# A change to a kernel

A Trainium2 kernel in Tile for eight cores. Each change is traced through the code before it is run; then its result is given, and at the end why.

## The inputs

From the reference program:

~~~python
D_MODEL = 1024
BATCH = 1
SEQ = 256
DEPTH = 1
POOL_WINDOWS = (2, 4, 8, 16)
POOL_GROUPS = 4
POOL_GC = 64
POOL_W = POOL_GROUPS * POOL_GC
M_HEADS = 4
M_DH = 64
M_W = M_HEADS * M_DH
M_CONV = 4
M_CHUNK = 128
A_HEADS = 8
A_DH = 64
A_W = A_HEADS * A_DH
MOBA_BLOCK = 256
MOBA_TOPK = 3
Q_BLOCK = 128
MIX_W = POOL_W + M_W + A_W
OFF_MQK = POOL_W
OFF_MV = OFF_MQK + 2 * M_W
OFF_MO = OFF_MV + M_W
OFF_MI = OFF_MO + M_W
OFF_MF = OFF_MI + M_HEADS
OFF_A = OFF_MF + M_HEADS
IN_W = OFF_A + 3 * A_W
D_FF = 2816
FFN_CONV = 3
EPS = 1e-6
kernel_name = 'hybrid_pool_mlstm_moba_convffn'
_drawn_inputs = setup_float32
def setup_float32(seed: int = 0) -> dict:
    key = jax.random.key(0)
    ks = jax.random.split(key, 18)
    nrm = jax.random.normal
    f32 = jnp.float32
    return {
        'x': nrm(ks[0], (BATCH, SEQ, D_MODEL), f32),
        'ln1_g': 1.0 + 0.02 * nrm(ks[1], (DEPTH, D_MODEL), f32),
        'w_in': nrm(ks[2], (DEPTH, D_MODEL, IN_W), f32) * D_MODEL ** -0.5,
        'pool_w': nrm(ks[3], (DEPTH, POOL_GROUPS, POOL_GC, POOL_GC), f32) * POOL_GC ** -0.5,
        'pool_scale': 1.0 + 0.1 * nrm(ks[4], (DEPTH, POOL_W), f32),
        'm_conv': nrm(ks[5], (DEPTH, M_CONV, 2 * M_W), f32) * M_CONV ** -0.5,
        'm_b_i': 0.1 * nrm(ks[6], (DEPTH, M_HEADS), f32),
        'm_b_f': jnp.linspace(3.0, 6.0, M_HEADS, dtype=f32)[None, :] + 0.01 * nrm(ks[7], (DEPTH, M_HEADS), f32),
        'm_norm_g': 1.0 + 0.02 * nrm(ks[8], (DEPTH, M_W), f32),
        'a_q_g': 1.0 + 0.02 * nrm(ks[9], (DEPTH, A_DH), f32),
        'a_k_g': 1.0 + 0.02 * nrm(ks[10], (DEPTH, A_DH), f32),
        'w_out': nrm(ks[11], (DEPTH, MIX_W, D_MODEL), f32) * MIX_W ** -0.5,
        'ln2_g': 1.0 + 0.02 * nrm(ks[12], (DEPTH, D_MODEL), f32),
        'w_up': nrm(ks[13], (DEPTH, D_MODEL, 2 * D_FF), f32) * D_MODEL ** -0.5,
        'ffn_conv': nrm(ks[14], (DEPTH, FFN_CONV, 2 * D_FF), f32) * FFN_CONV ** -0.5,
        'w_down': nrm(ks[15], (DEPTH, D_FF, D_MODEL), f32) * D_FF ** -0.5,
    }
def setup_float32(seed=0):
    import zlib
    import numpy as np
    out = dict(_drawn_inputs(seed))
    spreads = {}
    factors = {'ln1_g': 3.854,
     'm_b_i': 195.212,
     'm_norm_g': 29.081,
     'a_q_g': 8.0,
     'a_k_g': 8.0,
     'ln2_g': 4.284}
    for name, (base, spread) in spreads.items():
        noise = np.random.default_rng([zlib.crc32(name.encode()), seed]).standard_normal(out[name].shape)
        drawn = base * np.exp(spread * noise) if base else spread * noise
        out[name] = __import__('jax').numpy.asarray(drawn.astype(out[name].dtype))
    for name, factor in factors.items():
        out[name] = (out[name] * factor).astype(out[name].dtype)
    return out
def setup_inputs():
    return {k: jnp.asarray(v).astype(jnp.bfloat16) for k, v in setup_float32(0).items()}
~~~

## The kernel

This version passes the check below.

~~~python
import numpy as np
import ml_dtypes
import concourse.bass as bass
from concourse import mybir
dt = mybir.dt
F32, BF, F32R = dt.float32, dt.bfloat16, dt.float32r
AF = mybir.ActivationFunctionType
OP = mybir.AluOpType
AX = mybir.AxisListType
ALL = ("core_a", "core_b", "hbm")
EPS = 1e-6
NEG = -1e30
WARM1, WARM2, WARM3 = 4, 3, 5
GROUPS = [list(range(8))]
def input_shard_spec():
    return {"w_out": (None, None, ALL), "w_down": (None, ALL, None)}
def _consts():
    i = np.arange(128)
    ident = np.eye(128)
    upper = (i[:, None] <= i[None, :]).astype(np.float32)
    mask_e = np.where(i[:, None] <= i[None, :], 0.0, NEG)
    mask_l = np.where(i[None, :] <= i[:, None], 0.0, NEG)
    return np.concatenate([ident, -upper, -mask_e, mask_l], axis=1).astype(ml_dtypes.bfloat16)
def _pool_mats():
    out = np.zeros((4, 128, 384), np.float32)
    for g, w in enumerate((2, 4, 8, 16)):
        a = np.zeros((256, 256), np.float32)
        for t in range(256):
            lo = max(t + 1 - w, 0)
            a[t, lo:t + 1] = 1.0 / (t + 1 - lo)
            a[t, t] -= 1.0
        out[g, :, 0:256] = a[:, 0:128].T
        out[g, :, 256:384] = a[128:256, 128:256].T
    return out.reshape(512, 384).astype(ml_dtypes.bfloat16)
def kernel(tc, ins, outs):
    nc = tc.nc
    with tc.sbuf_pool(name="sb", bufs=1) as sb, tc.psum_pool(name="ps", bufs=1) as ps:
        with tc.manual_schedule():
            _emit(nc, tc, sb, ps, ins, outs[0])
def _emit(nc, tc, sb, ps, ins, out):
    x, w_in, w_up = ins["x"][0], ins["w_in"][0], ins["w_up"][0]
    cb_dram = nc.inline_tensor(_consts(), name="cb_const")
    pm_dram = nc.inline_tensor(_pool_mats(), name="pm_const")
    V, A, T, G = nc.vector, nc.scalar, nc.tensor, nc.gpsimd
    def S(shape, dtype, name):
        return sb.tile(shape, dtype, name=name)
    def P(shape, dtype, name, bank):
        return ps.tile(shape, dtype, name=name, tag="b%d" % bank)
    mix_all = [S([128, 8, 128], BF, "mix_all%d" % t) for t in range(2)]
    x1_all = [S([128, 8, 128], BF, "x1_all%d" % t) for t in range(2)]
    ssq_all = [S([128, 8, 1], F32, "ssq_all%d" % t) for t in range(2)]
    a2a_in = [S([128, 8, 128], BF, "a2a_in%d" % t) for t in range(2)]
    fin = [S([128, 8, 128], BF, "fin%d" % t) for t in range(2)]
    xs = S([128, 2, 1024], BF, "xs")
    cb = S([128, 512], BF, "cb")
    rowa = S([8, 128], BF, "rowa")
    rowb = S([6, 128], BF, "rowb")
    rowc = S([3, 128], BF, "rowc")
    frow = S([64, 352], BF, "frow")
    wg = S([128, 8, 8], BF, "wg")
    wqk = S([128, 8, 128], BF, "wqk")
    wm = S([128, 8, 128], BF, "wm")
    wv = S([128, 8, 224], BF, "wv")
    b8 = S([128, 8], BF, "b8")
    pw = S([64, 32], BF, "pw")
    pm = S([128, 384], BF, "pm")
    xo = S([128, 2, 128], BF, "xo")
    V.memset(rowb[:], 0.0)
    V.memset(rowc[:], 0.0)
    nc.sync.dma_start(out=xs[:, 0], in_=x[0:128, :])
    nc.sync.dma_start(out=cb[:, 0:128], in_=cb_dram[:, 0:128])
    nc.sync.dma_start(out=xs[:, 1], in_=x[128:256, :])
    A.preload_act_table_set("natural_log_exp_and_others")
    ap = A.partition_id()
    ah = ap // 2
    A.dma_start(out=wm[:, :, 0:64], in_=w_in[:, bass.ds(ah * 64 + 256, 64)].rearrange("(k p) d -> p k d", p=128))
    A.dma_start(out=wm[:, :, 64:128], in_=w_in[:, bass.ds(ah * 64 + 512, 64)].rearrange("(k p) d -> p k d", p=128))
    nc.sync.dma_start(out=wg[:], in_=w_in[:, 1280:1288].rearrange("(k p) d -> p k d", p=128))
    sp = nc.sync.partition_id()
    sh = sp // 2
    def wload(dst, off, n):
        nc.sync.dma_start(out=dst, in_=w_in[:, bass.ds(off, n)].rearrange("(k p) d -> p k d", p=128))
    nc.sync.dma_start(out=rowb[0:4, :].rearrange("j (a d) -> j a d", a=2),
                      in_=ins["m_conv"][0].rearrange("j (a d) -> j a d", a=2)[:, :, bass.ds(sh * 64, 64)])
    wload(wqk[:, :, 0:64], sp * 64 + 1288, 64)
    wload(wqk[:, :, 64:128], sp * 64 + 1800, 64)
    wload(wv[:, :, 64:128], sh * 64 + 768, 64)
    wload(wv[:, :, 0:64], sp * 64 + 2312, 64)
    wload(wv[:, :, 128:192], sh * 64, 64)
    wload(wv[:, :, 192:224], sp * 32 + 1024, 32)
    G.dma_start(out=rowa[:], in_=ins["ln1_g"][0].rearrange("(k p) -> k p", p=128))
    G.dma_start(out=cb[:, 128:512], in_=cb_dram[:, 128:512])
    G.dma_start(out=rowb[4:5, 0:64], in_=ins["a_q_g"][:, :])
    G.dma_start(out=rowb[5:6, 0:64], in_=ins["a_k_g"][:, :])
    G.dma_start(out=b8[:, 0:4], in_=ins["m_b_i"][:, :].to_broadcast([128, 4]))
    G.dma_start(out=b8[:, 4:8], in_=ins["m_b_f"][:, :].to_broadcast([128, 4]))
    G.memset(frow[:], 0.0)
    gp = G.partition_id()
    gh = gp // 2
    fc = ins["ffn_conv"][0]
    G.dma_start(out=frow[0:3, :], in_=fc[:, bass.ds(gp * 352, 352)])
    G.dma_start(out=frow[32:35, :], in_=fc[:, bass.ds(gp * 352 + 2816, 352)])
    G.dma_start(out=rowc[0:1, 0:32], in_=ins["pool_scale"][:, bass.ds(gp * 32, 32)])
    G.dma_start(out=rowc[1:2, 0:32], in_=ins["m_norm_g"][:, bass.ds(gp * 32, 32)])
    G.dma_start(out=rowc[2:3, :], in_=ins["ln2_g"][:, bass.ds(gp * 128, 128)])
    G.dma_start(out=pm[:], in_=pm_dram[bass.ds(gh * 128, 128), :])
    G.dma_start(out=pw[:], in_=ins["pool_w"][0].rearrange("g c d -> (g c) d")[bass.ds(gh * 64, 64), bass.ds((gp % 2) * 32, 32)])
    G.dma_start(out=xo[:], in_=x[:, bass.ds(gp * 128, 128)].rearrange("(t p) d -> p t d", p=128))
    wo = S([128, 8, 128], BF, "wo")
    wod = ins["w_out"][0]
    nc.sync.dma_start(out=wo[0:64], in_=wod[512:1024].rearrange("(r p) d -> p r d", p=64))
    nc.sync.dma_start(out=wo[64:96], in_=wod[0:256].rearrange("(r p) d -> p r d", p=32))
    nc.sync.dma_start(out=wo[96:128], in_=wod[256:512].rearrange("(r p) d -> p r d", p=32))
    wu = S([128, 8, 2, 352], BF, "wu")
    for a in range(2):
        nc.sync.dma_start(out=wu[:, :, a, :], in_=w_up[:, bass.ds(sp * 352 + 2816 * a, 352)].rearrange("(k p) d -> p k d", p=128))
    wd = S([128, 3, 1024], BF, "wd")
    nc.sync.dma_start(out=wd[:, 0:2], in_=ins["w_down"][0][0:256].rearrange("(k p) d -> p k d", p=128))
    nc.sync.dma_start(out=wd[0:96, 2], in_=ins["w_down"][0][256:352])
    ones_b = S([128, 512], BF, "ones_b")
    nones = S([128, 128], F32, "nones")
    zpad = S([128, 259], BF, "zpad")
    vz = S([128, 2, 193], BF, "vz")
    zer = S([128, 128], F32, "zer")
    epsc = S([128, 1], F32, "epsc")
    us = S([128, 3, 2, 258], BF, "us")
    V.memset(ones_b[:], 1.0)
    V.memset(nones[:], -1.0)
    V.memset(zpad[:, 0:3], 0.0)
    V.memset(vz[:, :, 128:129], 1.0)
    V.memset(zer[:], 0.0)
    V.memset(us[:, :, :, 0:2], 0.0)
    V.memset(epsc[:], EPS)
    lneps = S([128, 1], F32, "lneps")
    V.memset(lneps[:], float(np.log(EPS)))
    vp = V.partition_id()
    vh = vp // 2
    vo = (vp % 2) * 32
    dmy = P([128, 512], F32, "dmy", 7)
    def dummy(n, w=512):
        for _ in range(n):
            T.matmul(dmy[:, 0:w], ones_b[:, 0:128], ones_b[:, 0:w], start=True, stop=True)
    I_b, mE, mL = cb[:, 0:128], cb[:, 256:384], cb[:, 384:512]
    cf = S([128, 256], F32, "cf")
    I_f, nU_f = cf[:, 0:128], cf[:, 128:256]
    def rsqrt(dst, src, scale=1.0, bias=0.0):
        A.activation(dst, src, AF.Ln, scale=scale, bias=bias)
        A.activation(dst, dst, AF.Exp, scale=-0.5)
    cc_cm = tc.collective(replica_groups=GROUPS, shared_outs=[b[:] for b in mix_all + x1_all + ssq_all + a2a_in + fin], sems=10)
    cc = cc_cm.__enter__()
    s_mix, s_x1, s_a2a, s_fin, s_ssq = [cc.sems[2 * i:2 * i + 2] for i in range(5)]
    dummy(4)
    ssx = S([128, 2], F32, "ssx")
    junk = S([128, 1024], BF, "junk")
    junk2 = S([128, 2], F32, "junk2")
    pxT = [P([128, 4, 128], BF, "pxT%d" % i, (0, 1, 2, 6)[i]) for i in range(4)]
    pxT4 = P([128, 2, 128], BF, "pxT4", 4)
    xT = S([128, 2, 8, 128], BF, "xT")
    cola = S([128, 8], F32, "cola")
    colb = S([128, 6], F32, "colb")
    colc = S([128, 3], F32, "colc")
    fcol = S([128, 3, 64], F32, "fcol")
    Ir = S([128, 128], F32R, "Ir")
    ptra = P([128, 8], BF, "ptra", 5)
    V.tensor_copy(cf[:, 0:128], cb[:, 0:128])
    V.tensor_copy(Ir[:], cb[:, 0:128])
    for t in range(2):
        for k in range(8):
            dst = pxT4[:, k - 6] if t == 1 and k >= 6 else pxT[2 * t + k // 4][:, k % 4]
            T.transpose(dst, xs[:, t, k * 128:k * 128 + 128], I_b)
            if t == 0 and k == 3:
                T.transpose(ptra[:], rowa[:], I_b[0:8, 0:8])
                V.tensor_copy(cola[:], ptra[:])
        A.activation(junk[:], xs[:, t], AF.Square, accum_out=ssx[:, t:t + 1])
        for h in range(2):
            n = 2 if t == 1 and h == 1 else 4
            V.tensor_tensor(xT[:, t, 4 * h:4 * h + n], pxT[2 * t + h][:, 0:n],
                            cola[:, 4 * h:4 * h + n].unsqueeze(2).to_broadcast([128, n, 128]), OP.mult)
    r = S([128, 2], F32R, "r")
    A.activation(junk2[:], ssx[:], AF.Ln, scale=1.0 / 1024, bias=epsc[:])
    A.activation(xT[:, 1, 6], pxT4[:, 0], AF.Copy, scale=cola[:, 6:7])
    A.activation(xT[:, 1, 7], pxT4[:, 1], AF.Copy, scale=cola[:, 7:8])
    A.activation(r[:], junk2[:], AF.Exp, scale=-0.5)
    ptrb = P([128, 6], BF, "ptrb", 5)
    T.transpose(ptrb[:], rowb[:], I_b[0:6, 0:6])
    V.tensor_copy(colb[:], ptrb[:])
    diag = S([128, 4, 128], BF, "diag")
    for j in range(1):
        V.tensor_scalar(diag[:, j], I_b, colb[:, j:j + 1], None, OP.mult)
    pg = P([128, 2, 8], F32, "pg", 3)
    for t in range(2):
        for k in range(8):
            T.matmul(pg[:, t], xT[:, t, k], wg[:, k], start=k == 0, stop=k == 7)
    prbc = P([128, 256], F32, "prbc", 6)
    for t in range(2):
        T.matmul(prbc[:, t * 128:t * 128 + 128], r[:, t:t + 1].to_broadcast([128, 128]), Ir[:], start=True, stop=True)
    rbc = S([128, 256], F32, "rbc")
    A.copy(rbc[:], prbc[:])
    gz = S([128, 2, 2], F32, "gz")
    V.tensor_tensor(gz[:].unsqueeze(3), pg[:].rearrange("p t (a h) -> p t a h", a=2)[:, :, :, bass.ds(vh, 1)],
                    r[:].bitcast(F32).unsqueeze(2).unsqueeze(3).to_broadcast([128, 2, 2, 1]), OP.mult)
    V.tensor_copy(cf[:, 128:256], cb[:, 128:256])
    V.tensor_tensor(gz[:].unsqueeze(3), gz[:].unsqueeze(3),
                    b8[:].rearrange("p (a h) -> p a h", a=2)[:, :, bass.ds(vh, 1)].unsqueeze(1).to_broadcast([128, 2, 2, 1]), OP.add)
    gi, gf = gz[:, :, 0], gz[:, :, 1]
    for j in range(1, 2):
        V.tensor_scalar(diag[:, j], I_b, colb[:, j:j + 1], None, OP.mult)
    gqk = S([64, 1], F32, "gqk")
    V.tensor_scalar(gqk[:], colb[0:64, 4:5], colb[0:64, 5:6], 0.125, OP.mult, OP.mult)
    tl = S([128, 2], F32, "tl")
    V.scalar_tensor_tensor(tl[:], gf, -1.0, gf, OP.mult, OP.min)
    for j in range(2, 4):
        V.tensor_scalar(diag[:, j], I_b, colb[:, j:j + 1], None, OP.mult)
    A.activation(tl[:], tl[:], AF.Exp)
    A.activation(tl[:], tl[:], AF.Ln, bias=1.0)
    pzT = P([128, 256], F32, "pzT", 0)
    for k in range(8):
        T.matmul(pzT[:], wm[:, k], xT[:, :, k], start=k == 0, stop=k == 7)
    lf = S([128, 2], F32, "lf")
    V.scalar_tensor_tensor(lf[:], gf, 0.0, tl[:], OP.min, OP.subtract)
    V.tensor_tensor(zpad[:, 3:259], pzT[:], rbc[:], OP.mult)
    rf = r[:].bitcast(F32)
    epsv = S([128, 2], F32, "epsv")
    eps64 = S([128, 2], BF, "eps64")
    negr = S([128, 2], F32, "negr")
    V.tensor_scalar(epsv[:], ssx[:], EPS / 1024, EPS * EPS, OP.mult, OP.add)
    V.tensor_scalar(eps64[:], ssx[:], EPS / 16, 64 * EPS * EPS, OP.mult, OP.add)
    V.tensor_scalar(negr[:], rf, -1.0, None, OP.mult)
    pqk = P([128, 256], F32, "pqk", 2)
    pgc = P([128, 2], F32, "pgc", 3)
    for k in range(8):
        T.matmul(pqk[:], wqk[:, k], xT[:, :, k], start=k == 0, stop=k == 7)
        if k == 2:
            T.matmul(pgc[:], nU_f, lf[:], start=True, stop=False, skip_group_check=True)
            T.matmul(pgc[:, 1:2], nones[:], lf[:, 0:1], start=False, stop=True, skip_group_check=True)
    ng = S([128, 2], F32, "ng")
    acol = S([128, 2], F32, "acol")
    V.tensor_tensor(acol[:], gi, pgc[:], OP.add)
    V.tensor_copy(ng[:], pgc[:])
    pc = P([128, 256], F32, "pc", 6)
    for j in range(4):
        T.matmul(pc[:], diag[:, j], zpad[:, j:j + 256], start=j == 0, stop=j == 3)
    sqk = S([128, 256], BF, "sqk")
    A.activation(sqk[:], pqk[:], AF.Square)
    qT = S([64, 256], F32R, "qT")
    kT = S([64, 256], F32R, "kT")
    A.activation(qT[:], pqk[0:64], AF.Copy, scale=gqk[:])
    ec = S([128, 256], F32, "ec")
    A.activation(ec[:], pc[:], AF.Exp, scale=-1.0)
    pab = [P([128, 128], F32, "pab%d" % t, (5, 0)[t]) for t in range(2)]
    for t in range(2):
        T.matmul(pab[t][:], acol[:, t:t + 1].to_broadcast([128, 128]), I_f, start=True, stop=True)
    M = S([128, 256], F32, "M")
    V.tensor_tensor_scan(M[:, 0:128], zer[:], pab[0][:], 0.0, OP.max, OP.max)
    V.tensor_tensor_scan(M[:, 128:256], zer[:], pab[1][:], M[:, 127:128], OP.max, OP.max)
    fd = S([128, 18, 128], BF, "fd")
    def taps(eng, aj, ms):
        for m in ms:
            mc = 96 if m == 2 else 128
            for a, j in aj:
                eng.tensor_scalar(fd[0:mc, a * 9 + j * 3 + m, 0:mc], I_b[0:mc, 0:mc], fcol[0:mc, m, 32 * a + j:32 * a + j + 1], None, OP.mult)
    AJ = [(a, j) for a in range(2) for j in range(3)]
    pz = P([128, 2, 128], F32, "pz", 4)
    pz2 = P([128, 2, 96], F32, "pz2", 7)
    def proj(dst, lo, hi, ts):
        for t in ts:
            for k in range(8):
                T.matmul(dst[:, t], xT[:, t, k], wv[:, k, lo:hi], start=k == 0, stop=k == 7)
    psk = P([128, 260], F32, "psk", 1)
    for t in range(2):
        T.matmul(psk[64:128, t * 128:t * 128 + 128], eps64[:, t:t + 1].to_broadcast([128, 64]), I_b, start=True, stop=False)
        T.matmul(psk[64:128, t * 128:t * 128 + 128], ones_b[64:128, 0:64], sqk[64:128, t * 128:t * 128 + 128], start=False, stop=True)
    for t in range(2):
        T.matmul(psk[:, 256 + t:257 + t], sqk[0:64, t * 128:t * 128 + 128], ones_b[0:64, 0:1], start=True, stop=True)
    proj(pz, 0, 128, [0])
    pmc = P([128, 2], F32, "pmc", 3)
    for t in range(2):
        T.matmul(pmc[:, t:t + 1], M[0:1, t * 128:t * 128 + 128], nones[0:1, 0:1], start=True, stop=True)
    proj(pz, 0, 128, [1])
    pfr = P([128, 3, 64], BF, "pfr", 5)
    for m in range(3):
        mc = 96 if m == 2 else 128
        T.transpose(pfr[0:mc, m], frow[:, m * 128:m * 128 + mc], I_b[0:64, 0:64])
    ptrc = P([128, 3], BF, "ptrc", 7)
    T.transpose(ptrc[:], rowc[:], I_b[0:3, 0:3])
    rk = S([128, 256], F32, "rk")
    A.activation(ec[:], ec[:], AF.Ln, bias=1.0)
    A.activation(ec[:], ec[:], AF.Exp, scale=-1.0)
    rsqrt(rk[64:128], psk[64:128, 0:256], 1.0 / 64)
    E = S([128, 3, 128], F32, "E")
    G.tensor_scalar(E[:, 1], M[:, 128:256], acol[:, 0:1], 0.0, OP.subtract, OP.max)
    V.scalar_tensor_tensor(E[:, 0], M[:, 0:128], acol[:, 0:1], mE, OP.subtract, OP.max)
    mq = S([64, 256], BF, "mq")
    mk = S([64, 256], BF, "mk")
    V.tensor_tensor(mq[:], pc[0:64], ec[0:64], OP.mult)
    V.scalar_tensor_tensor(mk[:], pc[64:128], 0.125, ec[64:128], OP.mult, OP.mult)
    rq = S([128, 2], F32, "rq")
    V.scalar_tensor_tensor(rq[:], psk[:, 256:258], 1.0 / 64, epsv[:], OP.mult, OP.add)
    V.tensor_tensor(kT[:], pqk[64:128], rk[64:128], OP.mult)
    V.scalar_tensor_tensor(E[:, 2], M[:, 128:256], acol[:, 1:2], mE, OP.subtract, OP.max)
    nmt = S([128, 2], F32, "nmt")
    V.tensor_tensor(nmt[:], pmc[:], ng[:], OP.add)
    va = vz[:, :, 0:64]
    A.copy(fcol[:, 0:2], pfr[:, 0:2])
    A.copy(fcol[0:96, 2], pfr[0:96, 2])
    rsqrt(rq[:], rq[:])
    A.activation(E[:], E[:], AF.Exp, scale=-1.0)
    taps(G, AJ, [0])
    pqkm = P([128, 3, 128], F32, "pqkm", 0)
    T.matmul(pqkm[:, 0:2].rearrange("p a b -> p (a b)"), mk[:, 0:128], mq[:], start=True, stop=True)
    T.matmul(pqkm[:, 2], mk[:, 128:256], mq[:, 128:256], start=True, stop=True)
    pS = [P([128, 256], F32, "pS0", 6), P([128, 256], F32, "pS1", 1)]
    for t in range(2):
        n = 128 * (t + 1)
        T.matmul(pS[t][:, n - 128:n], I_b, mL, start=True, stop=False, skip_group_check=True)
        T.matmul(pS[t][:, 0:n], qT[:, t * 128:t * 128 + 128], kT[:, 0:n], start=False, stop=True, skip_group_check=True)
    proj(pz2, 128, 224, [0])
    nmax = S([128, 2], F32, "nmax")
    V.tensor_scalar(nmt[:], nmt[:], 40.0, -34.0, OP.min, OP.max)
    V.tensor_tensor(vz[:, :, 0:128], pz[:], rf.unsqueeze(2).to_broadcast([128, 2, 128]), OP.mult)
    V.tensor_reduce(nmax[:, 0:1], pS[0][:, 0:128], AX.X, OP.max, negate=True)
    W = S([128, 3, 128], BF, "W")
    V.tensor_tensor(W[:], pqkm[:], E[:], OP.mult)
    V.tensor_tensor(nmax[:, 0:1], nmax[:, 0:1], rq[:, 0:1], OP.mult)
    V.tensor_reduce(nmax[:, 1:2], pS[1][:], AX.X, OP.max, negate=True)
    pn = P([128, 2, 65], F32, "pn", 3)
    T.matmul(pn[:, 0], W[:, 0], vz[:, 0, 64:129], start=True, stop=True)
    T.matmul(pn[:, 1], W[:, 1], vz[:, 0, 64:129], start=True, stop=False)
    T.matmul(pn[:, 1], W[:, 2], vz[:, 1, 64:129], start=False, stop=True)
    proj(pz2, 128, 224, [1])
    eD = S([128, 2], F32, "eD")
    den = S([128, 2], F32, "den")
    sqn = S([128, 2, 64], F32, "sqn")
    rsum = S([128, 2], F32, "rsum")
    Pm = S([128, 2, 256], BF, "Pm")
    eo = S([128, 2, 32], F32, "eo")
    rinv = S([128, 2], F32, "rinv")
    dg = S([128, 2, 128], BF, "dg")
    nsq = S([128, 2], F32, "nsq")
    hr = S([128, 2], F32, "hr")
    dT = S([64, 256], BF, "dT")
    PT = S([128, 3, 128], BF, "PT")
    hm = S([128, 2, 32], BF, "hm")
    mixT = [S([128, 128], BF, "mixT%d" % t) for t in range(2)]
    V.tensor_tensor(nmax[:, 1:2], nmax[:, 1:2], rq[:, 1:2], OP.mult)
    psc = S([128, 1], F32, "psc")
    V.tensor_copy(colc[:], ptrc[:])
    A.activation(eD[:], nmt[:], AF.Exp, scale=2.0, bias=lneps[:])
    A.activation(Pm[:, 0, 0:128], pS[0][:, 0:128], AF.Exp, bias=nmax[:, 0:1], scale=rq[:, 0:1], accum_out=rsum[:, 0:1])
    V.tensor_copy(den[:].unsqueeze(2), pn[:, :, 64:65])
    for t in range(2):
        A.activation(sqn[:, t], pn[:, t, 0:64], AF.Square, accum_out=nsq[:, t:t + 1])
    V.reciprocal(rinv[:, 0:1], rsum[:, 0:1])
    V.scalar_tensor_tensor(den[:], den[:], EPS, den[:], OP.mult, OP.mult)
    V.tensor_scalar(dg[:, 0], I_b, rinv[:, 0:1], None, OP.mult)
    V.tensor_tensor(eD[:], den[:], eD[:], OP.max)
    A.activation(Pm[:, 1], pS[1][:], AF.Exp, bias=nmax[:, 1:2], scale=rq[:, 1:2], accum_out=rsum[:, 1:2])
    for t in range(2):
        A.activation(hr[:, t:t + 1], nsq[:, t:t + 1], AF.Ln, scale=1.0 / 64, bias=eD[:, t:t + 1])
    V.tensor_tensor(vz[:, :, 129:193], pz2[:, :, 0:64], rf.unsqueeze(2).to_broadcast([128, 2, 64]), OP.mult)
    for t in range(2):
        A.activation(eo[:, t], pz2[:, t, 64:96], AF.Exp, scale=negr[:, t:t + 1])
    A.activation(hr[:], hr[:], AF.Exp, scale=-0.5)
    A.activation(eo[:], eo[:], AF.Ln, bias=1.0)
    V.reciprocal(rinv[:, 1:2], rsum[:, 1:2])
    pPT = [P([128, 128], F32, "pPT0", 2), P([128, 2, 128], F32, "pPT1", 6)]
    T.matmul(pPT[0][:], Pm[:, 0, 0:128], dg[:, 0], start=True, stop=True)
    V.tensor_scalar(dg[:, 1], I_b, rinv[:, 1:2], None, OP.mult)
    pd = P([64, 256], F32, "pd", 0)
    T.matmul(pd[:], vz[:, 0, 129:193], pm[:, 0:256], start=True, stop=False)
    T.matmul(pd[:, 128:256], vz[:, 1, 129:193], pm[:, 256:384], start=False, stop=True)
    A.copy(PT[:, 0], pPT[0][:])
    A.activation(eo[:], eo[:], AF.Exp, scale=-1.0)
    T.matmul(pPT[1][:, 0], Pm[:, 1, 0:128], dg[:, 1], start=True, stop=True)
    T.matmul(pPT[1][:, 1], Pm[:, 1, 128:256], dg[:, 1], start=True, stop=True)
    po = [P([64, 128], F32, "po0", 5), P([64, 128], F32, "po1", 1)]
    T.matmul(po[0][:], va[:, 0], PT[:, 0], start=True, stop=True)
    A.copy(PT[:, 1:3], pPT[1][:])
    V.tensor_copy(psc[64:96], colc[0:32, 0:1])
    V.tensor_copy(psc[96:128], colc[0:32, 1:2])
    V.tensor_copy(dT[:], pd[:])
    for t in range(2):
        V.scalar_tensor_tensor(hm[:, t], pn[:, t, bass.ds(vo, 32)], hr[:, t:t + 1], eo[:, t], OP.mult, OP.mult)
    py = P([128, 256], F32, "py", 0)
    T.matmul(py[64:96], pw[:], dT[:], start=True, stop=True)
    ph = [P([128, 128], F32, "ph%d" % t, (2, 7)[t]) for t in range(2)]
    for t in range(2):
        T.matmul(ph[t][96:128], hm[:, t], I_b, start=True, stop=True)
    T.matmul(po[1][:], va[:, 0], PT[:, 1], start=True, stop=False)
    T.matmul(po[1][:], va[:, 1], PT[:, 2], start=False, stop=True)
    A.copy(mixT[0][0:64], po[0][:])
    for t in range(2):
        A.activation(mixT[t][64:96], py[64:96, t * 128:t * 128 + 128], AF.Copy, scale=psc[64:96])
        V.tensor_scalar(mixT[t][96:128], ph[t][96:128], psc[96:128], None, OP.mult)
    A.copy(mixT[1][0:64], po[1][:])
    HT = range(2)
    for t in HT:
        cc.remote_dma_broadcast_einops(mix_all[t][:], mixT[t][:], remote_sem=s_mix[t], repeat="R p f -> S p R f")
    taps(V, AJ, [1, 2])
    px1 = [P([128, 128], F32, "px1_%d" % t, 5 + t) for t in HT]
    for t in HT:
        T.matmul(px1[t][:], xo[:, t], I_b, start=True, stop=False, skip_group_check=True)
    dmy = P([128, 512], F32, "dmy3", 4)
    dummy(WARM1)
    x1g = [S([128, 128], BF, "x1g%d" % t) for t in HT]
    x1q = [S([128, 128], BF, "x1q%d" % t) for t in HT]
    x1f = S([128, 2, 128], F32, "x1f")
    pss = P([128, 2], F32, "pss", 7)
    ssq = [S([128, 1], F32, "ssq%d" % t) for t in HT]
    for t in HT:
        cc.wait_inc(s_mix[t], 16, acquire=[mix_all[t][:]])
        for k in range(8):
            T.matmul(px1[t][:], wo[:, k], mix_all[t][:, k], start=False, stop=k == 7, skip_group_check=True)
        V.tensor_scalar(x1g[t][:], px1[t][:], colc[:, 2:3], None, OP.mult)
        cc.remote_dma_broadcast_einops(x1_all[t][:], x1g[t][:], remote_sem=s_x1[t], repeat="R p f -> S p R f")
        A.activation(x1q[t][:], px1[t][:], AF.Square)
    for t in HT:
        T.matmul(pss[:, t:t + 1], x1q[t][:], ones_b[:, 0:1], start=True, stop=True)
        V.tensor_copy(ssq[t][:], pss[:, t:t + 1])
        cc.remote_dma_broadcast_einops(ssq_all[t][:], ssq[t][:], remote_sem=s_ssq[t], repeat="R p f -> S p R f")
        A.copy(x1f[:, t], px1[t][:])
    dummy(WARM2)
    act = S([128, 3, 256], BF, "act")
    sg = S([128, 3, 128], F32, "sg")
    dn = [S([128, 8, 128], BF, "dn%d" % t) for t in HT]
    res = [S([128, 128], BF, "res%d" % t) for t in HT]
    r2 = [S([128, 1], F32R, "r2_%d" % t) for t in HT]
    q2 = [S([128, 1], F32, "q2_%d" % t) for t in HT]
    r2bc = [S([128, 128], F32, "r2bc%d" % t) for t in HT]
    pu, pcv, pdn, pf = {}, {}, {}, {}
    def mcs(m):
        return 96 if m == 2 else 128
    def norm(t):
        V.tensor_reduce(q2[t][:], ssq_all[t][:].rearrange("p r t -> p t r"), AX.X, OP.add)
        A.activation(q2[t][:], q2[t][:], AF.Ln, scale=1.0 / 1024, bias=epsc[:])
        A.activation(r2[t][:], q2[t][:], AF.Exp, scale=-0.5)
    def bcast(t):
        pr2 = P([128, 128], F32, "pr2_%d" % t, 3 + 4 * t)
        T.matmul(pr2[:], r2[t][:].to_broadcast([128, 128]), Ir[:], start=True, stop=True)
        V.tensor_copy(r2bc[t][:], pr2[:])
    def up(t, m):
        pu[t, m] = P([128, 2, 128], F32, "pu%d%d" % (t, m), m)
        for a in range(2):
            for k in range(8):
                T.matmul(pu[t, m][0:mcs(m), a], wu[:, k, a, m * 128:m * 128 + mcs(m)], x1_all[t][:, k], start=k == 0, stop=k == 7)
    def scale(t, m):
        mc = mcs(m)
        V.tensor_tensor(us[0:mc, m, :, 2 + 128 * t:130 + 128 * t], pu[t, m][0:mc],
                        r2bc[t][0:mc].unsqueeze(1).to_broadcast([mc, 2, 128]), OP.mult)
    def conv(t, m):
        mc = mcs(m)
        pcv[t, m] = P([128, 2, 128], F32, "pcv%d%d" % (t, m), 3 + m % 2)
        for a in range(2):
            for j in range(3):
                T.matmul(pcv[t, m][0:mc, a], fd[0:mc, a * 9 + j * 3 + m, 0:mc], us[0:mc, m, a, 128 * t + j:128 * t + j + 128], start=j == 0, stop=j == 2)
        A.activation(sg[0:mc, m], pcv[t, m][0:mc, 0], AF.Silu)
        V.tensor_tensor(act[0:mc, m, t * 128:t * 128 + 128], sg[0:mc, m], pcv[t, m][0:mc, 1], OP.mult)
    def down(t, m):
        mc = mcs(m)
        for n in range(2):
            if m == 0:
                pdn[t, n] = P([128, 512], F32, "pdn%d%d" % (t, n), 5 + n)
            T.matmul(pdn[t, n][:], act[0:mc, m, t * 128:t * 128 + 128], wd[0:mc, m, n * 512:n * 512 + 512], start=m == 0, stop=m == 2)
    def scatter(t):
        for n in range(2):
            dst, src = dn[t][:, 4 * n:4 * n + 4], pdn[t, n][:].rearrange("p (c f) -> p c f", c=4)
            if n == 0:
                V.tensor_copy(dst, src)
            else:
                A.copy(dst, src)
        cc.remote_dma_broadcast_einops(a2a_in[t][:], dn[t][:], remote_sem=s_a2a[t], rearrange="R p S f -> S p R f")
    def total(t):
        cc.wait_inc(s_a2a[t], 16, acquire=[a2a_in[t][:]])
        for k in range(8):
            T.matmul(pf[t][:], I_b, a2a_in[t][:, k], start=False, stop=k == 7, skip_group_check=True)
        V.tensor_copy(res[t][:], pf[t][:])
        cc.remote_dma_broadcast_einops(fin[t][:], res[t][:], remote_sem=s_fin[t], repeat="R p f -> S p R f")
    def residual(t):
        pf[t] = P([128, 128], F32, "pf%d" % t, t)
        T.matmul(pf[t][:], x1f[:, t], I_f, start=True, stop=False, skip_group_check=True)
    def store(t):
        cc.wait_inc(s_fin[t], 16, acquire=[fin[t][:]])
        nc.sync.dma_start(out=out[0, t * 128:t * 128 + 128, :], in_=fin[t][:].rearrange("p r f -> p (r f)"))
    cc.wait_inc(s_x1[0], 16, acquire=[x1_all[0][:]])
    up(0, 0)
    for t in HT:
        cc.wait_inc(s_ssq[t], 16, acquire=[ssq_all[t][:]])
        norm(t)
    up(0, 1)
    bcast(0)
    cc.wait_inc(s_x1[1], 16, acquire=[x1_all[1][:]])
    A.preload_act_table_set("silu_and_others")
    scale(0, 0)
    up(0, 2)
    scale(0, 1)
    bcast(1)
    conv(0, 0)
    scale(0, 2)
    up(1, 0)
    conv(0, 1)
    scale(1, 0)
    up(1, 1)
    conv(0, 2)
    scale(1, 1)
    down(0, 0)
    up(1, 2)
    down(0, 1)
    scale(1, 2)
    down(0, 2)
    scatter(0)
    conv(1, 0)
    conv(1, 1)
    residual(0)
    residual(1)
    conv(1, 2)
    down(1, 0)
    down(1, 1)
    down(1, 2)
    scatter(1)
    total(0)
    store(0)
    dmy = P([128, 512], F32, "dmy2", 2)
    dummy(WARM3)
    total(1)
    store(1)
    cc_cm.__exit__(None, None, None)
~~~

## The check

Each version is built for the chip and then run in the instruction-level simulator with its race detector on. The run must end, and the outputs must be finite and agree with the reference within bounds. A version can fail by a data race, a semaphore race, a deadlock, NaN or inf, wrong values, a read of memory that it has not written, or a refusal by the build. The simulator fills memory that was never written with NaN and refuses most reads of bytes that still belong to an earlier tile. Tile gives a tile its slot at its first write; tiles of one tag take their slots in the order in which the code first writes them, while other ready work may be reordered; a deadlock over slots is found when the kernel is built. The race detector takes semaphore waits and drains, with what follows from them, as order. Queue order serves between TensorE's matmuls and transposes, except in the row-tile case below; on another engine it does not order a compute instruction's write after an earlier compute instruction's read, whatever the distance. It also counts as data races, when nothing orders them, two engines on one PSUM bank and 32-partition quadrant, reads included; two matmuls from different row tiles of one tiling mode into one bank and quadrant; and two Pool instructions in which different Q7 cores both read or both write the same 16 partitions, the cores being counted from each operand's start partition. A wait on an engine's compute instruction covers its earlier compute instructions. Most reads of SBUF or PSUM bytes last written under another tensor's name are refused, padding included.

## Change 1, to the kernel above

~~~diff
--- before.py
+++ after.py
@@ -62,10 +62,11 @@
     wm = S([128, 8, 128], BF, "wm")
     wv = S([128, 8, 224], BF, "wv")
     b8 = S([128, 8], BF, "b8")
-    pw = S([64, 32], BF, "pw")
+    pw = S([128, 128], BF, "pw")
     pm = S([128, 384], BF, "pm")
     xo = S([128, 2, 128], BF, "xo")
     V.memset(rowb[:], 0.0)
+    V.memset(pw[:], 0.0)
     V.memset(rowc[:], 0.0)
     nc.sync.dma_start(out=xs[:, 0], in_=x[0:128, :])
     nc.sync.dma_start(out=cb[:, 0:128], in_=cb_dram[:, 0:128])
@@ -104,7 +105,7 @@
     G.dma_start(out=rowc[1:2, 0:32], in_=ins["m_norm_g"][:, bass.ds(gp * 32, 32)])
     G.dma_start(out=rowc[2:3, :], in_=ins["ln2_g"][:, bass.ds(gp * 128, 128)])
     G.dma_start(out=pm[:], in_=pm_dram[bass.ds(gh * 128, 128), :])
-    G.dma_start(out=pw[:], in_=ins["pool_w"][0].rearrange("g c d -> (g c) d")[bass.ds(gh * 64, 64), bass.ds((gp % 2) * 32, 32)])
+    G.dma_start(out=pw[0:64, 64:96], in_=ins["pool_w"][0].rearrange("g c d -> (g c) d")[bass.ds(gh * 64, 64), bass.ds((gp % 2) * 32, 32)])
     G.dma_start(out=xo[:], in_=x[:, bass.ds(gp * 128, 128)].rearrange("(t p) d -> p t d", p=128))
     wo = S([128, 8, 128], BF, "wo")
     wod = ins["w_out"][0]
@@ -120,14 +121,23 @@
     ones_b = S([128, 512], BF, "ones_b")
     nones = S([128, 128], F32, "nones")
     zpad = S([128, 259], BF, "zpad")
-    vz = S([128, 2, 193], BF, "vz")
+    vz = S([128, 2, 384], BF, "vz")
+    hm = S([128, 2, 128], BF, "hm")
+    blk = S([128, 128], BF, "blk")
+    psc = S([128, 1], F32, "psc")
     zer = S([128, 128], F32, "zer")
     epsc = S([128, 1], F32, "epsc")
     us = S([128, 3, 2, 258], BF, "us")
     V.memset(ones_b[:], 1.0)
     V.memset(nones[:], -1.0)
     V.memset(zpad[:, 0:3], 0.0)
-    V.memset(vz[:, :, 128:129], 1.0)
+    V.memset(vz[:, :, 64:128], 0.0)
+    V.memset(vz[:, :, 192:193], 1.0)
+    V.memset(vz[:, :, 320:384], 0.0)
+    V.memset(hm[:], 0.0)
+    V.memset(blk[0:64], 0.0)
+    V.memset(blk[64:128], 1.0)
+    V.memset(psc[0:64], 1.0)
     V.memset(zer[:], 0.0)
     V.memset(us[:, :, :, 0:2], 0.0)
     V.memset(epsc[:], EPS)
@@ -237,19 +247,19 @@
     acol = S([128, 2], F32, "acol")
     V.tensor_tensor(acol[:], gi, pgc[:], OP.add)
     V.tensor_copy(ng[:], pgc[:])
-    pc = P([128, 256], F32, "pc", 6)
-    for j in range(4):
-        T.matmul(pc[:], diag[:, j], zpad[:, j:j + 256], start=j == 0, stop=j == 3)
     sqk = S([128, 256], BF, "sqk")
     A.activation(sqk[:], pqk[:], AF.Square)
     qT = S([64, 256], F32R, "qT")
     kT = S([64, 256], F32R, "kT")
     A.activation(qT[:], pqk[0:64], AF.Copy, scale=gqk[:])
     ec = S([128, 256], F32, "ec")
+    pab = [P([128, 128], F32, "pab%d" % t, (5, 0)[t]) for t in range(2)]
+    for t in range(2):
+        T.matmul(pab[t][:], acol[:, t:t + 1].to_broadcast([128, 128]), I_f, start=True, stop=True)
+    pc = P([128, 256], F32, "pc", 6)
+    for j in range(4):
+        T.matmul(pc[:], diag[:, j], zpad[:, j:j + 256], start=j == 0, stop=j == 3)
     A.activation(ec[:], pc[:], AF.Exp, scale=-1.0)
-    pab = [P([128, 128], F32, "pab%d" % t, (5, 0)[t]) for t in range(2)]
-    for t in range(2):
-        T.matmul(pab[t][:], acol[:, t:t + 1].to_broadcast([128, 128]), I_f, start=True, stop=True)
     M = S([128, 256], F32, "M")
     V.tensor_tensor_scan(M[:, 0:128], zer[:], pab[0][:], 0.0, OP.max, OP.max)
     V.tensor_tensor_scan(M[:, 128:256], zer[:], pab[1][:], M[:, 127:128], OP.max, OP.max)
@@ -268,21 +278,21 @@
                 T.matmul(dst[:, t], xT[:, t, k], wv[:, k, lo:hi], start=k == 0, stop=k == 7)
     psk = P([128, 260], F32, "psk", 1)
     for t in range(2):
-        T.matmul(psk[64:128, t * 128:t * 128 + 128], eps64[:, t:t + 1].to_broadcast([128, 64]), I_b, start=True, stop=False)
-        T.matmul(psk[64:128, t * 128:t * 128 + 128], ones_b[64:128, 0:64], sqk[64:128, t * 128:t * 128 + 128], start=False, stop=True)
+        T.matmul(psk[:, t * 128:t * 128 + 128], eps64[:, t:t + 1].to_broadcast([128, 128]), I_b, start=t == 0, stop=False, skip_group_check=True)
+    T.matmul(psk[:, 0:256], blk[:], sqk[:], start=False, stop=True, skip_group_check=True)
     for t in range(2):
         T.matmul(psk[:, 256 + t:257 + t], sqk[0:64, t * 128:t * 128 + 128], ones_b[0:64, 0:1], start=True, stop=True)
     proj(pz, 0, 128, [0])
-    pmc = P([128, 2], F32, "pmc", 3)
-    for t in range(2):
-        T.matmul(pmc[:, t:t + 1], M[0:1, t * 128:t * 128 + 128], nones[0:1, 0:1], start=True, stop=True)
-    proj(pz, 0, 128, [1])
-    pfr = P([128, 3, 64], BF, "pfr", 5)
+    pfr = P([128, 3, 64], BF, "pfr", 0)
     for m in range(3):
         mc = 96 if m == 2 else 128
         T.transpose(pfr[0:mc, m], frow[:, m * 128:m * 128 + mc], I_b[0:64, 0:64])
     ptrc = P([128, 3], BF, "ptrc", 7)
     T.transpose(ptrc[:], rowc[:], I_b[0:3, 0:3])
+    pmc = P([128, 2], F32, "pmc", 3)
+    for t in range(2):
+        T.matmul(pmc[:, t:t + 1], M[0:1, t * 128:t * 128 + 128], nones[0:1, 0:1], start=True, stop=True)
+    proj(pz, 0, 128, [1])
     rk = S([128, 256], F32, "rk")
     A.activation(ec[:], ec[:], AF.Ln, bias=1.0)
     A.activation(ec[:], ec[:], AF.Exp, scale=-1.0)
@@ -290,6 +300,7 @@
     E = S([128, 3, 128], F32, "E")
     G.tensor_scalar(E[:, 1], M[:, 128:256], acol[:, 0:1], 0.0, OP.subtract, OP.max)
     V.scalar_tensor_tensor(E[:, 0], M[:, 0:128], acol[:, 0:1], mE, OP.subtract, OP.max)
+    V.scalar_tensor_tensor(E[:, 2], M[:, 128:256], acol[:, 1:2], mE, OP.subtract, OP.max)
     mq = S([64, 256], BF, "mq")
     mk = S([64, 256], BF, "mk")
     V.tensor_tensor(mq[:], pc[0:64], ec[0:64], OP.mult)
@@ -297,14 +308,16 @@
     rq = S([128, 2], F32, "rq")
     V.scalar_tensor_tensor(rq[:], psk[:, 256:258], 1.0 / 64, epsv[:], OP.mult, OP.add)
     V.tensor_tensor(kT[:], pqk[64:128], rk[64:128], OP.mult)
-    V.scalar_tensor_tensor(E[:, 2], M[:, 128:256], acol[:, 1:2], mE, OP.subtract, OP.max)
+    V.tensor_copy(colc[:], ptrc[:])
+    V.tensor_copy(psc[64:96], colc[0:32, 0:1])
+    V.tensor_copy(psc[96:128], colc[0:32, 1:2])
     nmt = S([128, 2], F32, "nmt")
     V.tensor_tensor(nmt[:], pmc[:], ng[:], OP.add)
-    va = vz[:, :, 0:64]
+    va = vz[:, :, 0:128]
+    A.activation(E[:], E[:], AF.Exp, scale=-1.0)
     A.copy(fcol[:, 0:2], pfr[:, 0:2])
     A.copy(fcol[0:96, 2], pfr[0:96, 2])
     rsqrt(rq[:], rq[:])
-    A.activation(E[:], E[:], AF.Exp, scale=-1.0)
     taps(G, AJ, [0])
     pqkm = P([128, 3, 128], F32, "pqkm", 0)
     T.matmul(pqkm[:, 0:2].rearrange("p a b -> p (a b)"), mk[:, 0:128], mq[:], start=True, stop=True)
@@ -314,20 +327,20 @@
         n = 128 * (t + 1)
         T.matmul(pS[t][:, n - 128:n], I_b, mL, start=True, stop=False, skip_group_check=True)
         T.matmul(pS[t][:, 0:n], qT[:, t * 128:t * 128 + 128], kT[:, 0:n], start=False, stop=True, skip_group_check=True)
-    proj(pz2, 128, 224, [0])
     nmax = S([128, 2], F32, "nmax")
     V.tensor_scalar(nmt[:], nmt[:], 40.0, -34.0, OP.min, OP.max)
-    V.tensor_tensor(vz[:, :, 0:128], pz[:], rf.unsqueeze(2).to_broadcast([128, 2, 128]), OP.mult)
+    V.tensor_tensor(vz[:, :, 0:256].rearrange("p t (w d) -> p t w d", w=2)[:, :, :, 0:64], pz[:].rearrange("p t (w d) -> p t w d", w=2),
+                    rf.unsqueeze(2).unsqueeze(3).to_broadcast([128, 2, 2, 64]), OP.mult)
     V.tensor_reduce(nmax[:, 0:1], pS[0][:, 0:128], AX.X, OP.max, negate=True)
     W = S([128, 3, 128], BF, "W")
     V.tensor_tensor(W[:], pqkm[:], E[:], OP.mult)
     V.tensor_tensor(nmax[:, 0:1], nmax[:, 0:1], rq[:, 0:1], OP.mult)
     V.tensor_reduce(nmax[:, 1:2], pS[1][:], AX.X, OP.max, negate=True)
     pn = P([128, 2, 65], F32, "pn", 3)
-    T.matmul(pn[:, 0], W[:, 0], vz[:, 0, 64:129], start=True, stop=True)
-    T.matmul(pn[:, 1], W[:, 1], vz[:, 0, 64:129], start=True, stop=False)
-    T.matmul(pn[:, 1], W[:, 2], vz[:, 1, 64:129], start=False, stop=True)
-    proj(pz2, 128, 224, [1])
+    T.matmul(pn[:, 0], W[:, 0], vz[:, 0, 128:193], start=True, stop=True)
+    T.matmul(pn[:, 1], W[:, 1], vz[:, 0, 128:193], start=True, stop=False)
+    T.matmul(pn[:, 1], W[:, 2], vz[:, 1, 128:193], start=False, stop=True)
+    proj(pz2, 128, 224, [0, 1])
     eD = S([128, 2], F32, "eD")
     den = S([128, 2], F32, "den")
     sqn = S([128, 2, 64], F32, "sqn")
@@ -338,13 +351,10 @@
     dg = S([128, 2, 128], BF, "dg")
     nsq = S([128, 2], F32, "nsq")
     hr = S([128, 2], F32, "hr")
-    dT = S([64, 256], BF, "dT")
+    dT = S([128, 256], BF, "dT")
     PT = S([128, 3, 128], BF, "PT")
-    hm = S([128, 2, 32], BF, "hm")
     mixT = [S([128, 128], BF, "mixT%d" % t) for t in range(2)]
     V.tensor_tensor(nmax[:, 1:2], nmax[:, 1:2], rq[:, 1:2], OP.mult)
-    psc = S([128, 1], F32, "psc")
-    V.tensor_copy(colc[:], ptrc[:])
     A.activation(eD[:], nmt[:], AF.Exp, scale=2.0, bias=lneps[:])
     A.activation(Pm[:, 0, 0:128], pS[0][:, 0:128], AF.Exp, bias=nmax[:, 0:1], scale=rq[:, 0:1], accum_out=rsum[:, 0:1])
     V.tensor_copy(den[:].unsqueeze(2), pn[:, :, 64:65])
@@ -357,7 +367,7 @@
     A.activation(Pm[:, 1], pS[1][:], AF.Exp, bias=nmax[:, 1:2], scale=rq[:, 1:2], accum_out=rsum[:, 1:2])
     for t in range(2):
         A.activation(hr[:, t:t + 1], nsq[:, t:t + 1], AF.Ln, scale=1.0 / 64, bias=eD[:, t:t + 1])
-    V.tensor_tensor(vz[:, :, 129:193], pz2[:, :, 0:64], rf.unsqueeze(2).to_broadcast([128, 2, 64]), OP.mult)
+    V.tensor_tensor(vz[:, :, 256:320], pz2[:, :, 0:64], rf.unsqueeze(2).to_broadcast([128, 2, 64]), OP.mult)
     for t in range(2):
         A.activation(eo[:, t], pz2[:, t, 64:96], AF.Exp, scale=negr[:, t:t + 1])
     A.activation(hr[:], hr[:], AF.Exp, scale=-0.5)
@@ -366,33 +376,27 @@
     pPT = [P([128, 128], F32, "pPT0", 2), P([128, 2, 128], F32, "pPT1", 6)]
     T.matmul(pPT[0][:], Pm[:, 0, 0:128], dg[:, 0], start=True, stop=True)
     V.tensor_scalar(dg[:, 1], I_b, rinv[:, 1:2], None, OP.mult)
-    pd = P([64, 256], F32, "pd", 0)
-    T.matmul(pd[:], vz[:, 0, 129:193], pm[:, 0:256], start=True, stop=False)
-    T.matmul(pd[:, 128:256], vz[:, 1, 129:193], pm[:, 256:384], start=False, stop=True)
+    pd = P([128, 256], F32, "pd", 0)
+    T.matmul(pd[:], vz[:, 0, 256:384], pm[:, 0:256], start=True, stop=False)
+    T.matmul(pd[:, 128:256], vz[:, 1, 256:384], pm[:, 256:384], start=False, stop=True)
     A.copy(PT[:, 0], pPT[0][:])
     A.activation(eo[:], eo[:], AF.Exp, scale=-1.0)
     T.matmul(pPT[1][:, 0], Pm[:, 1, 0:128], dg[:, 1], start=True, stop=True)
     T.matmul(pPT[1][:, 1], Pm[:, 1, 128:256], dg[:, 1], start=True, stop=True)
-    po = [P([64, 128], F32, "po0", 5), P([64, 128], F32, "po1", 1)]
-    T.matmul(po[0][:], va[:, 0], PT[:, 0], start=True, stop=True)
+    pmx = [P([128, 128], F32, "pmx%d" % t, (5, 1)[t]) for t in range(2)]
+    T.matmul(pmx[0][:], va[:, 0], PT[:, 0], start=True, stop=False)
     A.copy(PT[:, 1:3], pPT[1][:])
-    V.tensor_copy(psc[64:96], colc[0:32, 0:1])
-    V.tensor_copy(psc[96:128], colc[0:32, 1:2])
     V.tensor_copy(dT[:], pd[:])
     for t in range(2):
-        V.scalar_tensor_tensor(hm[:, t], pn[:, t, bass.ds(vo, 32)], hr[:, t:t + 1], eo[:, t], OP.mult, OP.mult)
-    py = P([128, 256], F32, "py", 0)
-    T.matmul(py[64:96], pw[:], dT[:], start=True, stop=True)
-    ph = [P([128, 128], F32, "ph%d" % t, (2, 7)[t]) for t in range(2)]
-    for t in range(2):
-        T.matmul(ph[t][96:128], hm[:, t], I_b, start=True, stop=True)
-    T.matmul(po[1][:], va[:, 0], PT[:, 1], start=True, stop=False)
-    T.matmul(po[1][:], va[:, 1], PT[:, 2], start=False, stop=True)
-    A.copy(mixT[0][0:64], po[0][:])
-    for t in range(2):
-        A.activation(mixT[t][64:96], py[64:96, t * 128:t * 128 + 128], AF.Copy, scale=psc[64:96])
-        V.tensor_scalar(mixT[t][96:128], ph[t][96:128], psc[96:128], None, OP.mult)
-    A.copy(mixT[1][0:64], po[1][:])
+        V.scalar_tensor_tensor(hm[:, t, 96:128], pn[:, t, bass.ds(vo, 32)], hr[:, t:t + 1], eo[:, t], OP.mult, OP.mult)
+    T.matmul(pmx[0][:], pw[:], dT[:, 0:128], start=False, stop=False)
+    T.matmul(pmx[1][:], pw[:], dT[:, 128:256], start=True, stop=False)
+    T.matmul(pmx[0][:], hm[:, 0], I_b, start=False, stop=True)
+    T.matmul(pmx[1][:], hm[:, 1], I_b, start=False, stop=False)
+    T.matmul(pmx[1][:], va[:, 0], PT[:, 1], start=False, stop=False)
+    T.matmul(pmx[1][:], va[:, 1], PT[:, 2], start=False, stop=True)
+    V.tensor_scalar(mixT[0][:], pmx[0][:], psc[:], None, OP.mult)
+    A.activation(mixT[1][:], pmx[1][:], AF.Copy, scale=psc[:])
     HT = range(2)
     for t in HT:
         cc.remote_dma_broadcast_einops(mix_all[t][:], mixT[t][:], remote_sem=s_mix[t], repeat="R p f -> S p R f")
~~~

### Trace

1. Hunks in order.
- `pw` becomes `[128, 128]`, zeroed on Vector; its DMA now lands in `pw[0:64, 64:96]`.
- `vz` grows to 384 columns. `hm`, `blk` and `psc` are created early, with new memsets.
- The `pab` matmuls (banks 5, 0) move ahead of `pc` (bank 6).
- `psk` (bank 1) is built over all 128 partitions with `blk`.
- `pfr` moves from bank 5 to bank 0. `pfr` and `ptrc` (bank 7) are written before `pmc` (bank 3).
- `E[:, 2]`, the `colc`/`psc` copies and the `E` Exp move earlier.
- `va` and `pn` use new `vz` columns, and both `pz2` projections follow `pn`.
- `dT` and `pd` get 128 partitions. `po`, `py`, `ph` give way to `pmx` (banks 5, 1), with one scaled copy per half.

2. `pw`: does every byte read have a writer? `V.memset(pw[:], 0.0)` covers [128, 128], then the DMA overwrites rows 0:64, columns 64:96. The DMA is later in the code and overlaps the memset, so Tile orders it behind. As lhsT, `pw` sends its only nonzero columns to output partitions 64:96, which is the old placement of `py[64:96]`.

3. `vz`: columns by writer.
- 0:64 and 128:192 come from the scaled `pz`. The view `vz[:, :, 0:256]` with w=2, d=128, cut to `0:64`, gives starts 0 and 128. `pz` columns 0:64 are attention values and 64:128 are mLSTM values, so the mapping holds.
- 64:128 is memset 0, 192 is memset 1, 256:320 comes from `pz2`, and 320:384 is memset 0.
- 193:256 is never written. Readers are `va` 0:128, `pn` 128:193 and `pd` 256:384, so none touches 193:256.

The output pattern has three free dims (strides 384, 128, 1) with the partition count carried apart. `pz` is the only PSUM input, and `rf` is a stride-0 broadcast of shape [128, 2, 2, 64]. The operands are legal.

4. `psk` on bank 1. The t=0 matmul has `start=True`, writes columns 0:128, and clears the bits of the bank over all four quadrants. The t=1 matmul has `start=False` on columns 128:256: does it add stale `pxT[1]` data? The Trainium skill's PSUM page says a start clears the whole 2 KiB bank on the written quadrants and that a later matmul overwrites where the bit is clear. Columns 128:256 are therefore overwritten with `eps64[:, 1]`. The `blk` matmul then adds to 0:256, where all bits are now set.

5. Value of `psk`: `eps64[:, t]` broadcast to 128 columns against `I_b` gives `eps64[n]` on every partition. `blk` has rows 0:64 zero and 64:128 one, so each output is the sum of k squares over partitions 64 to 127. The reader `psk[64:128, 0:256]` gets the old number. `sqk` is written on all 128 partitions by `A.activation(sqk[:], pqk[:], AF.Square)`. The later starts on columns 256 and 257 clear bits but not data, and nothing accumulates on 0:256 afterwards. All row starts in this bank are now partition 0; the old row start of 64 is gone.

6. Order of `pab` before `pc`. PE now waits for `acol` before `pc`. `acol` needs `gi` and `pgc`, both produced earlier. Bank 5 was held by `ptrb`, read into `colb`; bank 0 by `pzT`, read into `zpad`. Both reads stand earlier on Vector. `ec` Exp still follows `pc`, so there is no cycle.

7. `pfr` in bank 0. Tag b0 runs pxT0, pzT, pab1, pfr, pqkm, pd, and later `pu`. PE waits at `pfr` for the second scan to read `pab[1]`. That scan needs only `pab` matmuls issued earlier on PE and the first scan. `frow` and `rowc` come from Pool-issued DMAs placed long before. `pqkm` then waits for the two `fcol` copies on ScalarE, now behind the `E` Exp. That Exp needs `E[:, 0]`, `E[:, 1]` and `E[:, 2]`, hence `M`, `acol` and `mE`, and no product of `pqkm`. Is any Vector instruction before `E[:, 2]` waiting for later PE work? Only the scans and `E[:, 0]` precede it. No loop forms.

8. The other waits before `pqkm`. Vector goes on to `mq`, `mk` (need `pc`, `ec`), `rq` (`psk`), `kT` (`rk`), `colc` (`ptrc`) and `nmt` (`pmc`). On PE, `psk`, `pfr`, `ptrc`, `pmc` all precede `pqkm`. `pmc` follows `ptrc` on PE, but Vector reads `ptrc` first and `pmc` second, so that order agrees.

9. Bank 7: `dmy`, `ptrc`, `pz2`, `pss`. `pz2` is first written after `pn`; its predecessor is freed by `V.tensor_copy(colc[:], ptrc[:])`, now emitted earlier. Bank 3: `pn` waits for `nmt` to read `pmc`. `pn` then reads `W` and the scaled `vz`, both Vector work that precedes any use of `pz2`.

10. `psc`: 0:64 by memset, 64:96 and 96:128 by copies from `colc[0:32]`. The three pieces cover 128 partitions before the scaled copies. Does any use precede the copies? The only readers are the two final `mixT` instructions.

11. `pd`/`dT`. lhsT `vz[:, 0, 256:384]` gives 128 outputs, with rows 64:128 zero because 320:384 is zero. `dT` is copied over 128 partitions, so the K=128 product with `pw` reads finite zeros there, times zero weights. The second `pd` matmul adds to columns 128:256, which the first set.

12. `hm`: memset fully, then `hm[:, t, 96:128]` is written from `pn`, `hr`, `eo`. Multiplied by `I_b`, it lands on output partitions 96:128; rows 0:96 receive zero.

13. `pmx[0]`, bank 5: start on `va[:, 0]` with `PT[:, 0]`, then `pw`, then `hm` with stop. `pmx[1]`, bank 1: start on `pw`, then `hm`, then two `va` products, the last with stop. Every matmul covers [128, 128], so each adds where the bit is set. The two open groups are in different banks, so neither start clears the other's bits. Bank 5's predecessor is now `pab[0]`, long read. Bank 1's is `pS[1]`, last read by the `Pm[:, 1]` Exp, which the preceding `pPT[1]` matmuls need anyway.

14. Could a waiting PE block `hm`? `hm` needs `pn`, `hr`, `eo`, `vo`; `eo` needs `pz2`, issued on PE before `pPT`. `A.copy(PT[:, 1:3])` needs `pPT[1]`, also earlier. Nothing before the `hm` matmuls depends on them.

15. Final copies: Vector reads bank 5 and ScalarE reads bank 1, so no shared bank. `psc` is a [128, 1] fp32 scalar for both. Rows 0:64 scale by 1, 64:96 by the pool scale, 96:128 by the norm gain, as the removed code did. `px1_0` takes bank 5 after `pmx[0]` is read; banks 2 and 7 simply lose `ph`.

16. Space: growth is about 1.6 KiB per partition (vz +764 B, hm +384, pw +192, blk +256), which is small against what the tiles sum to, well below 208 KiB.

17. Weighing: no fault survives. The riskiest new access is the `start=False` write of `psk` columns 128:256; it is closed by the bank-wide clearing of the t=0 matmul with `start=t == 0` over all four quadrants. Next is the zero padding of `vz`, closed by `V.memset(vz[:, :, 64:128], 0.0)` and `V.memset(vz[:, :, 320:384], 0.0)`. The forecast is that the version builds, ends and agrees with the reference.

Verdict before the run: it passes the check (chance of passing: 88 in 100).

### Result

The version passed the check.

## Why change 1 passed

A near version read memory that it had not written, or went out of bounds:

~~~text
concourse.bass_interp.WorkerFailure: Worker process crashed during simulation: 1 (exit code 1), 2 (exit code 1), 3 (exit code 1), 4 (exit code 1), 5 (exit code 1), 6 (exit code 1), 7 (exit code 1), 8 (exit code 1)
Worker 1 raised RuntimeError: Attempt to read data for sbuf tensor psc_180 (id: 39) accessed memory that's partially uninitialized
(The other workers' errors are in this exception's `raised`, and on stderr.)
~~~

From that version to this one:

~~~diff
--- before.py
+++ after.py
@@ -310,4 +310,6 @@
     V.tensor_tensor(kT[:], pqk[64:128], rk[64:128], OP.mult)
     V.tensor_copy(colc[:], ptrc[:])
+    V.tensor_copy(psc[64:96], colc[0:32, 0:1])
+    V.tensor_copy(psc[96:128], colc[0:32, 1:2])
     nmt = S([128, 2], F32, "nmt")
     V.tensor_tensor(nmt[:], pmc[:], ng[:], OP.add)
~~~

The easiest place to break was the folding of three separate outputs into one 128-row tile with one per-partition scale. Before the change, `psc` was read only at `psc[64:96]` and `psc[96:128]`. Now `V.tensor_scalar(mixT[0][:], pmx[0][:], psc[:], None, OP.mult)` and `A.activation(mixT[1][:], pmx[1][:], AF.Copy, scale=psc[:])` read all 128 rows.

Three writers cover them: `V.memset(psc[0:64], 1.0)`, `V.tensor_copy(psc[64:96], colc[0:32, 0:1])` and `V.tensor_copy(psc[96:128], colc[0:32, 1:2])`. The change removes the two copies from their old place and puts them back after `V.tensor_copy(colc[:], ptrc[:])`. The near version lacks exactly those two re-added lines, so rows 64 to 127 have no writer. Its message says a read of `psc_180` is "partially uninitialized", which fits a memset of rows 0 to 63 alone. The message does not name the reader, but the only readers of `psc` in the code are the two `mixT` scalings. The rule, from the statement of the check and the message, is that a read can fail the version when even part of its bytes have not been written.

The merged sums themselves hold because the padding columns of `pw`, `vz` and `hm` that the products read are zeroed, so each product adds zero outside its own rows.

On a chip. No chip run of this version is shown, and a pass in the simulator leaves that open.

The trace in hindsight. The forecast was right. Step 10 decided it: it lists the three writers of `psc`, and the near version's run shows what follows when two of them are missing. Step 4 settles the `psk` start flag with the skill's bank-wide clearing rule.

Step 16 gives the growth as "about 1.6 KiB per partition (vz +764 B, hm +384, pw +192, blk +256)". `vz` grows by 2 × 191 × 2 = 764 B, `hm` by 2 × 96 × 2 = 384, `pw` by 96 × 2 = 192, `blk` by 256. These sum to 1596 B, so the figure itself holds before any slot padding; but "well below 208 KiB" rests on a total never formed. The passing build settles that doubt, and the slot-order doubts of steps 6 to 9. The lists there are not complete: bank 0 later also holds `pf0`, and bank 7 later also holds `pr2_1`; neither bears on this change.

To carry over. When separate row-range outputs are merged into one tile scaled by a single per-partition column, check that the column has a writer for every row now read, especially where its writes were moved.
